# A change to a kernel

A Trainium2 kernel in Tile. Each change is traced through the code before it is run; then its result is given, and at the end why.

## The inputs

From the reference program:

~~~python
D_MODEL = 2048
BATCH = 1
SEQ = 256
DEPTH = 1
CHUNK = 64
MEM_LEN = 256
D_MIX = D_MODEL
D_POOL = D_MIX // 2
POOL_WINDOWS = (2, 4, 8, 16)
N_POOL_GROUPS = len(POOL_WINDOWS)
POOL_GROUP = D_POOL // N_POOL_GROUPS
D_GLA = D_MIX - D_POOL
GLA_HEADS = 4
GLA_DV = D_GLA // GLA_HEADS
GLA_DK = GLA_DV // 2
D_GLA_K = GLA_HEADS * GLA_DK
GLA_GATE_RANK = 16
GLA_GATE_TEMP = 16.0
XATTN_HEADS = 4
XATTN_HEAD_DIM = D_MODEL // XATTN_HEADS
D_FF = ((8 * D_MODEL // 3 + 255) // 256) * 256
RMS_EPS = 1e-6
IN_SPLITS = (D_POOL,
             D_POOL + D_GLA_K,
             D_POOL + 2 * D_GLA_K,
             D_POOL + 2 * D_GLA_K + D_GLA,
             D_POOL + 2 * D_GLA_K + 2 * D_GLA)
IN_COLS = D_POOL + 2 * D_GLA_K + 2 * D_GLA + GLA_GATE_RANK
kernel_name = "hymba_pool_gla_macaron_memxattn"
_drawn_inputs = setup_inputs
def setup_inputs(seed: int = 0) -> dict:
    key = jax.random.key(seed)
    ks = jax.random.split(key, 32)
    def dense(k, shape, fan_in):
        return jax.random.normal(k, shape, jnp.float32) * (fan_in ** -0.5)
    def gain(k, shape):
        return 1.0 + 0.02 * jax.random.normal(k, shape, jnp.float32)
    L = DEPTH
    return {
        "x": jax.random.normal(ks[0], (BATCH, SEQ, D_MODEL), jnp.float32),
        "mem": jax.random.normal(ks[1], (BATCH, MEM_LEN, D_MODEL), jnp.float32),
        "ffn1_norm": gain(ks[2], (L, D_MODEL)),
        "ffn1_w_gate": dense(ks[3], (L, D_MODEL, D_FF), D_MODEL),
        "ffn1_w_up": dense(ks[4], (L, D_MODEL, D_FF), D_MODEL),
        "ffn1_w_down": dense(ks[5], (L, D_FF, D_MODEL), D_FF),
        "mix_norm": gain(ks[6], (L, D_MODEL)),
        "w_in": dense(ks[7], (L, D_MODEL, IN_COLS), D_MODEL),
        "pool_w": dense(ks[8], (L, N_POOL_GROUPS, POOL_GROUP, POOL_GROUP), POOL_GROUP),
        "pool_scale": 1.0 + 0.1 * jax.random.normal(ks[9], (L, D_POOL), jnp.float32),
        "gla_w_a2": dense(ks[10], (L, GLA_GATE_RANK, D_GLA_K), GLA_GATE_RANK),
        "gla_b_a": 0.1 * jax.random.normal(ks[11], (L, D_GLA_K), jnp.float32),
        "gla_head_norm": gain(ks[12], (L, D_GLA)),
        "w_out": dense(ks[13], (L, D_MIX, D_MODEL), D_MIX),
        "xattn_norm": gain(ks[14], (L, D_MODEL)),
        "mem_norm": gain(ks[15], (L, D_MODEL)),
        "xattn_w_q": dense(ks[16], (L, D_MODEL, D_MODEL), D_MODEL),
        "xattn_w_kv": dense(ks[17], (L, D_MODEL, 2 * D_MODEL), D_MODEL),
        "xattn_w_o": dense(ks[18], (L, D_MODEL, D_MODEL), D_MODEL),
        "ffn2_norm": gain(ks[19], (L, D_MODEL)),
        "ffn2_w_gate": dense(ks[20], (L, D_MODEL, D_FF), D_MODEL),
        "ffn2_w_up": dense(ks[21], (L, D_MODEL, D_FF), D_MODEL),
        "ffn2_w_down": dense(ks[22], (L, D_FF, D_MODEL), D_FF),
        "final_norm": gain(ks[23], (D_MODEL,)),
    }
def setup_inputs(seed=0):
    import zlib
    import numpy as np
    out = dict(_drawn_inputs(seed))
    spreads = {}
    factors = {'ffn1_norm': 5.649,
     'mix_norm': 3.272,
     'gla_b_a': 3.692,
     'gla_head_norm': 8.0,
     'xattn_norm': 8.0,
     'mem_norm': 8.0,
     'ffn2_norm': 21.445,
     'final_norm': 8.263}
    for name, (base, spread) in spreads.items():
        noise = np.random.default_rng([zlib.crc32(name.encode()), seed]).standard_normal(out[name].shape)
        drawn = base * np.exp(spread * noise) if base else spread * noise
        out[name] = __import__('jax').numpy.asarray(drawn.astype(out[name].dtype))
    for name, factor in factors.items():
        out[name] = (out[name] * factor).astype(out[name].dtype)
    return out
~~~

## The kernel

This version passes the check below. Parts that the changes do not touch are left out, as marked.

~~~python
from contextlib import ExitStack
import concourse.bass as bass
import concourse.tile as tile
from concourse import mybir
from concourse.masks import make_identity
F32 = mybir.dt.float32
F32R = mybir.dt.float32r
AF = mybir.ActivationFunctionType
ALU = mybir.AluOpType
AX = mybir.AxisListType
PSUM = bass.MemoryType.PSUM
P = 128
D = 2048
S = 256
M = 256
FF = 5632
KT = D // P
NB = 512
CH = 64
H = 4
DK = 128
DV = 256
EPS = 1e-6
XHD = D // H
WINDOWS = (2, 4, 8, 16)
PAD = 16
G_FFN1, G_MIX, G_X, G_MEM, G_FFN2, G_PS, G_HN, G_BA, G_END = 0, 16, 32, 48, 64, 80, 88, 96, 100
class Stream:
    AHEAD = 2
    RAW = 3
    FIRST = 4
    def __init__(self):
        self.items = []
        self.units = []
        self.pending = []
    def _flush(self):
        due = [f for n, f in self.pending if n <= 0]
        self.pending = [(n, f) for n, f in self.pending if n > 0]
        self.items += [(None, f) for f in due]
# ... lines 40 to 51 stand in the diff
                f()
                continue
# ... lines 54 to 59 stand in the diff
            f(*w.pop(u))
def build(ctx, tc, I, out):
    nc = tc.nc
    st = Stream()
    head = ctx.enter_context(tc.tile_pool(name="head", bufs=1))
    main = ctx.enter_context(tc.tile_pool(name="main", bufs=1))
    wpool = ctx.enter_context(tc.tile_pool(name="wpool", bufs=1))
    const = ctx.enter_context(tc.tile_pool(name="const", bufs=1))
    tmp = ctx.enter_context(tc.tile_pool(name="tmp", bufs=1))
    psum = ctx.enter_context(tc.tile_pool(name="psum", bufs=4, space=PSUM))
    scope = {"stack": None}
    def open_scope(name):
        def f():
            scope["stack"] = ExitStack()
            scope["pool"] = scope["stack"].enter_context(
                tc.tile_pool(name=name, bufs=1, reuse_waits="tile")
            )
        return f
    def close_scope():
        scope["stack"].close()
        scope["stack"] = None
    def ptile(name):
        return psum.tile([P, 2, NB], F32, tag="ps", name=name)
    def four(ps):
        return ps.rearrange("p a (b c) -> p (a b) c", c=S)
    cnt = [0]
    def uid(s):
# ... lines 87 to 95 stand in the diff
        for s in shape[1:]:
            n *= s
        t = pool.tile([shape[0], -(-n // LINE) * LINE], dt, tag=tag, name=name, bufs=bufs)[:, :n]
        if len(shape) == 3:
            t = t.rearrange("p (a b) -> p a b", b=shape[2])
        elif len(shape) == 4:
            t = t.rearrange("p (a b c) -> p a b c", b=shape[2], c=shape[3])
# ... lines 103 to 122 stand in the diff
    sums = ctl("sums", [P, 2])
    chain = ctl("chain", [P, 2, 8])
    X = main.tile([P, 2, D], F32, tag="X", name="X")
    xs = main.tile([P, KT, 2, S], F32R, tag="xs", name="xs")
# ... lines 127 to 129 left out
    def bc(r, n=2):
        return r.unsqueeze(1).to_broadcast([P, n, r.shape[1]])
    def f32(ap):
        return ap.bitcast(F32)
    def rsqrt(dst, sums, n, w):
        v, r = chain[:, 0, :w], chain[:, 1, :w]
        nc.vector.tensor_scalar(
            out=v, in0=sums, scalar1=0.25 / n, scalar2=0.25 * EPS, op0=ALU.mult, op1=ALU.add
# ... lines 138 to 140 left out
        if w == 1:
            nc.vector.tensor_scalar(
                out=v, in0=v, scalar1=dst, scalar2=r, op0=ALU.mult, op1=ALU.add
            )
        else:
            nc.vector.tensor_tensor(out=v, in0=v, in1=dst, op=ALU.mult)
# ... lines 147 to 153 stand in the diff
        nc.tensor.matmul(ps[:, t * P : (t + 1) * P], ones, d, start=True, stop=True)
    def split_scaled(dst, kt, src, scale):
        hi = nc.scalar.activation(dst[:, kt, 0, :], src, AF.Copy, scale=scale)
        nc.vector.scalar_tensor_tensor(
            out=dst[:, kt, 1, :], in0=src, scalar=scale, in1=f32(dst[:, kt, 0, :]),
            op0=ALU.mult, op1=ALU.subtract,
        )
        return hi
    def split(hi, lo, src):
        nc.scalar.copy(hi, src)
        nc.vector.tensor_tensor(out=lo, in0=src, in1=f32(hi), op=ALU.subtract)
    def split_pair(dst, kt, src):
        split(dst[:, kt : kt + 2, 0, :], dst[:, kt : kt + 2, 1, :], src)
    def row_squares(src, c):
# ... lines 168 to 174 stand in the diff
        if spread_too:
            diag["R"] = [diagonal(Rcol[:, t : t + 1]) for t in range(2)]
    def spread_norm():
# ... lines 178 to 183 stand in the diff
        nc.scalar.copy(c, ps[:, :, S:])
        nc.vector.tensor_tensor(out=dst, in0=ps[:, :, :S], in1=c, op=ALU.add)
        if scale is not None:
            nc.vector.tensor_tensor(out=dst, in0=dst, in1=bc(scale), op=ALU.mult)
    def block_a(srcs, act, evict, delays=(0, 1)):
        n_k = 4 * len(srcs)
        held = {}
        def unit(gi):
            def fn(wh, wl):
                if gi == 0:
                    held["ps"] = [ptile(uid("pa")) for _ in range(2)]
                wh, wl = (w.rearrange("p (k n) -> p k n", n=NB) for w in (wh, wl))
                for kk in range(4):
                    k = 4 * gi + kk
                    last = k == n_k - 1
                    a = act[:, k]
                    for n in range(4):
                        ps = held["ps"][n // 2][:, n % 2, :]
                        cols = slice(n * P, (n + 1) * P)
                        parts = [(ps, wh[:, kk, cols], a.rearrange("p a b -> p (a b)")),
                                 (ps[:, S:], wl[:, kk, cols], a[:, 0, :])]
                        if last:
                            parts.reverse()
                        for i, (o, w, x) in enumerate(parts):
                            nc.tensor.matmul(
                                o, w, x, start=k == 0 and i == 0, stop=last and i == 1
                            )
            return fn
        for gi, src in enumerate(srcs):
# ... lines 213 to 215 left out
    def products(ps, act, k, h, wh, wl, first, last):
        tok = slice(h * P, (h + 1) * P)
        parts = [(act[:, k, 0, tok], wh), (act[:, k, 0, tok], wl), (act[:, k, 1, tok], wh)]
        for i, (a, w) in enumerate(parts):
            nc.tensor.matmul(ps, a, w, start=first and i == 0, stop=last and i == 2)
    def block_t(srcs, act, evict, delays=(0, 0)):
        n_k = 2 * len(srcs)
        held = {}
        def unit(gi):
            def fn(wh, wl):
                if gi == 0:
                    held["ps"] = [ptile(uid("pt")) for _ in range(2)]
                wh, wl = (w.rearrange("p (k j n) -> p k j n", j=2, n=NB) for w in (wh, wl))
                for j in range(2):
                    for kk in range(2):
                        k = 2 * gi + kk
                        for h in range(2):
                            products(held["ps"][j][:, h, :], act, k, h, wh[:, kk, j], wl[:, kk, j],
                                     k == 0, k == n_k - 1)
            return fn
        for gi, src in enumerate(srcs):
# ... lines 237 to 242 stand in the diff
        def unit(gi):
            def fn(wh, wl):
                if gi == 0:
                    held["ps"] = ptile(uid("pb"))
                wh, wl = (w.rearrange("p (k n) -> p k n", n=NB) for w in (wh, wl))
                for kk in range(4):
                    k = 4 * gi + kk
                    for h in range(2):
                        products(held["ps"][:, h, :], act, k, h, wh[:, kk], wl[:, kk],
                                 k == 0, k == n_k - 1)
            return fn
        for gi, src in enumerate(srcs):
            st.unit(src, unit(gi))
        st.op(lambda: evict(held["ps"]), delay)
    def wload(dst, w, k0, n, n0, cols=NB):
# ... lines 258 to 260 left out
    def wblock(w, n0, k0=0, nk=KT):
        def src(k):
# ... lines 263 to 265 left out
    def wwide(w, n0, k0=0, nk=KT):
        def src(k):
            def load(raw):
                raw = raw.rearrange("p (k n) -> p k n", n=2 * NB)
                if len(loaded) < 3:
                    for kk in range(2):
                        parts = (0, NB) if not loaded else (0,)
                        for c in parts:
                            n = 2 * NB // len(parts)
                            wload(raw[:, kk : kk + 1, c : c + n], w, k + kk, 1, n0 + c, n)
                            next(first_loads, None)
                else:
                    wload(raw, w, k, 2, n0, 2 * NB)
                loaded.append(1)
            return load
        return [src(k0 + k) for k in range(0, nk, 2)]
    def wtwo(wa, wb, n0, k0=0, nk=KT):
        def src(k):
            def load(raw):
                raw = raw.rearrange("p (k j n) -> p k j n", j=2, n=NB)
                for j, w in enumerate((wa, wb)):
# ... lines 287 to 293 stand in the diff
        for name, at, n in names:
            queue.dma_start(t[at : at + n, :], I[name].rearrange("o (k p) -> (o k) p", p=P))
    def turn_gains(lo, hi):
        ps = ptile(uid("pgain"))
        nc.tensor.transpose(ps[:, 0, :P], rows["gain"], ident)
        nc.vector.tensor_copy(gains[:, lo:hi], ps[:, 0, lo:hi])
    def load_x(c):
        cols = slice(c * S, (c + 1) * S)
        nc.sync.dma_start(X[:, :, cols], I["x"][0].rearrange("(h p) d -> p h d", p=P)[:, :, cols])
# ... lines 303 to 307 left out
    def x_chunk(c):
        v = ptile(uid("px"))[:, 0, :].rearrange("p (a b) -> p a b", a=2)
        k = 2 * c
        for j in range(2):
            for h in range(2):
                nc.tensor.transpose(
                    v[:, j, h * P : (h + 1) * P], X[:, h, (k + j) * P : (k + j + 1) * P], ident
                )
        for j in range(2):
            rows["hi", c] = split_scaled(xs, k + j, v[:, j, :], gcol(G_FFN1 + k + j))
    def x_squares(c):
        with tc.issue_after(rows["hi", c].ins):
            row_squares([X[:, h, c * S : (c + 1) * S] for h in range(2)], c)
    def more_gains():
        gain_columns(
            [("mix_norm", G_MIX, 16), ("xattn_norm", G_X, 16), ("mem_norm", G_MEM, 16),
# ... lines 324 to 331 stand in the diff
            nc.vector.scalar_tensor_tensor(
                out=x, in0=ps, scalar=scale, in1=x, op0=ALU.mult, op1=ALU.add
            )
        return evict
    def fold(c, gain):
        v = four(ptile(uid("px")))
# ... lines 338 to 343 left out
        for j in range(4):
            split_scaled(xs, 4 * c + j, v[:, j, :], gcol(gain + 4 * c + j))
        for h in range(2):
            q = tmp.tile([P, NB], F32, tag="j", name=uid("j"), bufs=2)
# ... lines 348 to 350 left out
    def into_x(w, act, scale, gain=None, k0=0, nk=KT, spread_too=True):
        for b in range(2):
            block_t(wwide(w, b * 2 * NB, k0, nk), act, residual(scale, b))
            if gain is not None:
# ... lines 355 to 375 stand in the diff
            v = four(ptile(uid("ph")))
            for i in range(4):
                for h in range(2):
                    nc.tensor.transpose(
                        v[:, i, h * P : (h + 1) * P], g[:, h, i * P : (i + 1) * P], ident
                    )
            split(ys[:, k : k + 4, 0, :], ys[:, k : k + 4, 1, :], v)
# ... lines 383 to 395 stand in the diff
    st.op(lambda: turn_gains(0, G_MIX))
    for c in range(8):
        st.op(lambda c=c: x_chunk(c), c - 1)
    for c in range(8):
        st.op(lambda c=c: x_squares(c), 6)
    st.op(lambda: finish_norm(8, False), 7)
    st.op(more_gains, 8)
# ... lines 403 to 417 stand in the diff
        return t[:, : 2 * (S + PAD)].rearrange("p (a b) -> p a b", a=2)
    def as_four(t):
        return t[:, : 4 * S].rearrange("p (a b) -> p a b", a=4)
    def ev_pool(b):
        def evict(p, ps):
            g = 2 * b + p
            w = WINDOWS[g]
# ... lines 425 to 431 stand in the diff
                nc.vector.tensor_tensor(
                    out=dst[:, :, lo:L], in0=src[:, :, lo:L], in1=src[:, :, lo - n : L - n], op=ALU.add
                )
                src, dst, other, n = dst, other, dst, 2 * n
            nc.vector.scalar_tensor_tensor(
                out=src[:, :, PAD : PAD + w - 1], in0=src[:, :, PAD : PAD + w - 1], scalar=float(w),
                in1=bc(invc[:, : w - 1]), op0=ALU.mult, op1=ALU.mult,
            )
            nc.vector.scalar_tensor_tensor(
                out=src[:, :, PAD:], in0=src[:, :, PAD:], scalar=1.0 / w, in1=u[:, :, PAD:],
                op0=ALU.mult, op1=ALU.subtract,
            )
            split_pair(ys, 8 + 2 * g, src[:, :, PAD:])
# ... lines 445 to 450 left out
    def pool_unit(wh, wl):
        wh, wl = (w.rearrange("p (g t d) -> p g t d", g=4, t=2) for w in (wh, wl))
        for g in range(4):
            ps = ptile(uid("pp"))
            for dt in range(2):
                parts = [(w, ct, a) for ct in range(2) for w, a in ((wh, 0), (wl, 0), (wh, 1))]
# ... lines 457 to 470 left out
    def split_a(w, raw):
        src = raw[:, : KT * 16].rearrange("p (k c) -> p k c", c=16)
# ... lines 473 to 475 left out
    def a_unit(w):
        ps = mix["pa"] = ptile(uid("pa"))
        w = w.rearrange("p (k c) -> p k c", c=P)
        for k in range(KT):
            nc.tensor.matmul(
                ps[:, 0, :], w[:, k, :], xs[:, k].rearrange("p a b -> p (a b)"),
                start=k == 0, stop=k == KT - 1,
            )
    def ev_a():
        ps = mix["pa"]
        c = ctile()
# ... lines 487 to 498 stand in the diff
            nc.scalar.activation(z[:, h, :], v[:, h, :], AF.Identity, bias=gcol(G_BA + h))
        nc.scalar.activation(e, z, AF.Abs)
        nc.scalar.activation(e, e, AF.Exp, scale=-1.0)
        nc.scalar.activation(e, e, AF.Ln, bias=1.0)
        nc.vector.scalar_tensor_tensor(
            out=z, in0=z, scalar=0.0, in1=e, op0=ALU.min, op1=ALU.subtract
# ... lines 505 to 511 stand in the diff
        E = mt("E", [P, 4 * 4])
        nc.scalar.activation(E, ends.rearrange("p a b -> p (a b)"), AF.Exp, scale=1.0 / 16)
        nc.vector.tensor_tensor(
            out=e.rearrange("p h (c t) -> p (h c) t", t=CH),
            in0=ends.to_broadcast([P, 16, CH]),
# ... lines 517 to 523 stand in the diff
        nc.vector.tensor_tensor(out=F[:, 0, :], in0=Ev[:, :, 1], in1=Ev[:, :, 2], op=ALU.mult)
        nc.vector.tensor_tensor(out=F[:, 1, :], in0=Ev[:, :, 2], in1=Ev[:, :, 3], op=ALU.mult)
        nc.vector.tensor_tensor(out=F[:, 2, :], in0=F[:, 0, :], in1=Ev[:, :, 3], op=ALU.mult)
    def ev_q(p, ps):
        if p == 0:
            mt("q", [P, H, S])
# ... lines 530 to 536 stand in the diff
            mt("k", [P, H, S])
        k = mix["k"][:, 2 * p : 2 * p + 2, :]
        joined(ps, k)
        nc.vector.tensor_tensor(out=k, in0=k, in1=mix["e"][:, 2 * p : 2 * p + 2, :], op=ALU.mult)
    block_a(wblock(w_in, 0), xs, ev_pool(0))
    block_a(wblock(w_in, NB), xs, ev_pool(1))
    st.unit(load_a, a_unit, split_a)
# ... lines 544 to 549 left out
        st.op(lambda g=g: pool_out(g))
    def ev_v(b):
        def evict(ps):
            if b == 0:
                mt("v", [P, 2, 2 * NB])
                s = mt("ST", [P, 2, S])
                nc.gpsimd.memset(s[64:128, 0, 0:CH], 0.0)
                nc.gpsimd.memset(s[64:128, 1, 2 * CH : 3 * CH], 0.0)
            for h in range(2):
                nc.scalar.activation(
                    mix["v"][:, h, b * NB : (b + 1) * NB], ps[:, h, :], AF.Copy, scale=Rcol[:, h : h + 1]
                )
# ... lines 562 to 567 left out
        at = (0, 3 * CH, 5 * CH)
# ... lines 569 to 576 left out
        ps = ptile(uid("pq"))
# ... lines 578 to 607 left out
    def head_norms(b):
# ... lines 609 to 618 left out
        mix["diag"] = [diagonal(r[:, i : i + 1]) for i in range(4)]
    def head_scale(b):
        ps = ptile(uid("ps"))
        for i in range(4):
            spread(ps[:, i // 2, :], i % 2, mix["diag"][i])
        for i in range(2):
            oz = mix["oz", b][:, 2 * i : 2 * i + 2, :]
            nc.vector.tensor_tensor(out=oz, in0=oz, in1=bc(ps[:, i, :S]), op=ALU.mult)
    def ev_g(b):
# ... lines 628 to 634 stand in the diff
                    out=t[:, vt, :], in0=mix["oz", b][:, 2 * p + vt, :], scalar=gcol(G_HN + 2 * h + vt),
                    in1=t[:, vt, :], op0=ALU.mult, op1=ALU.mult,
                )
            split_pair(ys, 8 + 2 * h, t)
        return evict
    for b in range(2):
        block_b(wblock(w_in, (4 + b) * NB), xs, ev_v(b))
# ... lines 642 to 646 left out
        st.op(lambda b=b: head_norms(b), 4)
        st.op(lambda b=b: head_scale(b), 5)
# ... lines 649 to 668 left out
    def mem_fold(c):
        v = four(ptile(uid("tm")))
        for j in range(4):
            for h in range(2):
                nc.tensor.transpose(
                    v[:, j, h * P : (h + 1) * P],
                    xa[f"mem{h}"][:, c * NB + j * P : c * NB + (j + 1) * P], ident,
                )
        for j in range(4):
            split_scaled(xs, 4 * c + j, v[:, j, :], gcol(G_MEM + 4 * c + j))
    st.op(mem_in, 2)
    st.op(mem_norm, 6)
    into_x(I["w_out"][0], ys, 1.0, G_X)
    w_q, w_kv, w_o = I["xattn_w_q"][0], I["xattn_w_kv"][0], I["xattn_w_o"][0]
# ... lines 683 to 689 stand in the diff
        if p == 0:
            xt("K", [P, 4, 2, M], F32R, tag="kv", bufs=2)
        t = ttile()
        joined(ps, t)
        split_pair(xa["K"], 2 * p, t)
    def ev_V(ps):
        V = xt("V", [P, 2, 2, XHD], F32R, tag="kv", bufs=2)
        split(V[:, :, 0, :], V[:, :, 1, :], ps)
    def logits(h):
        ps = ptile(uid("pl"))
        for t in range(2):
            tok = slice(t * P, (t + 1) * P)
            parts = [(d, a, b) for d in range(4) for a, b in ((0, 0), (0, 1), (1, 0))]
# ... lines 703 to 707 left out
        scale = XHD ** -0.5
# ... lines 709 to 721 left out
        ps = ptile(uid("pt"))
# ... lines 723 to 725 left out
                    ps[:, mtile, t * P : (t + 1) * P], xa["P"][:, t, mtile * P : (mtile + 1) * P], ident
# ... lines 727 to 729 left out
    def values(h):
        for p in range(2):
            ps = ptile(uid("pv"))
            for d in range(2):
                col = slice((2 * p + d) * P, (2 * p + d + 1) * P)
                parts = [(m, a, b) for m in range(2) for a, b in ((0, 0), (0, 1), (1, 0))]
# ... lines 736 to 741 left out
    for h in range(H):
        if h == H - 1:
            for c in range(4):
                st.op(lambda c=c: mem_fold(c), c + 2)
        block_a(wblock(w_q, h * NB), xs, ev_Q(h))
    for h in range(H):
        block_a(wblock(w_kv, h * NB), xs, ev_K)
        st.op(lambda h=h: logits(h), 2)
        st.op(lambda h=h: probs(h), 3)
# ... lines 751 to 761 stand in the diff
            down_end(wd, k0, nk)
        else:
            into_x(wd, ys, 0.5, None, k0, nk)
    def down_end(wd, k0, nk):
        acc_ps, kept = {}, []
        def mm(b, k, h, wh, wl):
            wh, wl = (w.rearrange("p (k j n) -> p k j n", j=2, n=NB) for w in (wh, wl))
            for j in range(2):
                nb = 2 * b + j
# ... lines 771 to 777 left out
        def unit(b, k):
            def fn(wh, wl):
                for h in range(2):
                    mm(b, k, h, wh, wl)
            return fn
        def end_unit(b):
            def fn(wh, wl):
                kept.append((wh, wl))
                mm(b, nk - 2, 0, wh, wl)
# ... lines 787 to 794 stand in the diff
            )
            nc.scalar.activation(o, xn, AF.Square, accum_out=ss[:, h, nb : nb + 1])
            if nb < 3 or h == 0:
                nc.gpsimd.tensor_tensor(out=o, in0=xn, in1=fin["gB"][:, cols], op=ALU.mult)
        def row_factor(h):
            nc.vector.tensor_reduce(out=sums[:, h : h + 1], in_=ss[:, h, :4], axis=AX.X, op=ALU.add)
            rsqrt(Rcol[:, h : h + 1], sums[:, h : h + 1], D, 1)
        def finish(h, c, engine=None):
            cols = slice(c * NB, (c + 1) * NB)
            x, o, r = fin[c][:, h, :], X[:, h, cols], Rcol[:, h : h + 1]
            if h == 1 and c == 3:
                nc.vector.scalar_tensor_tensor(
                    out=o, in0=o, scalar=r, in1=fin["gB"][:, cols], op0=ALU.mult, op1=ALU.mult
                )
            elif engine is nc.scalar:
                nc.scalar.activation(o, x, AF.Copy, scale=r)
            else:
                nc.vector.tensor_scalar_mul(o, x, r)
            nc.sync.dma_start(out[0, h * P : (h + 1) * P, cols], o)
        def second_half():
            row_factor(0)
            finish(0, 0, nc.scalar)
            finish(0, 3)
            mm(0, nk - 2, 1, *kept[0])
            finish(0, 1, nc.scalar)
            finish(0, 2)
            mm(1, nk - 2, 1, *kept[1])
            row_factor(1)
            for c in range(4):
                finish(1, c, nc.scalar if c == 1 else None)
        def ready_sqrt():
            tc.keep_in_program_order(nc.scalar.activation(sums, Rcol, AF.Sqrt))
        st.op(ready_sqrt, 8)
        for b in range(2):
            for i, src in enumerate(wwide(wd, b * 2 * NB, k0, nk - 2)):
                st.unit(src, unit(b, 2 * i))
        for b in range(2):
# ... lines 832 to 845 stand in the diff
        ]
        if own:
            own(parts[0], raw)
            return parts
        hi, lo = parts
        step = {0: NB, 1: 2 * NB, 2: 2 * NB}.get(u, 4 * NB)
        for c in range(0, 4 * NB, step):
            part = slice(c, c + step)
            split(hi[:, part], lo[:, part], raw[:, part])
        return hi, lo
    open_scope("s_ffn1")()
    load_x(0)
# ... lines 858 to 864 stand in the diff
        'ffn2_w_up', 'ffn2_w_down', 'final_norm']
_OUT = (1, S, D)
def program(shapes):
# ... lines 868 to 884 left out
~~~

## The check

Each version is built for the chip and then run in the instruction-level simulator with its race detector on. The run must end, and the outputs must be finite and agree with the reference within bounds. A version can fail by a data race, a semaphore race, a deadlock, NaN or inf, wrong values, a read of memory that it has not written, or a refusal by the build. The simulator fills memory that was never written with NaN and refuses most reads of bytes that still belong to an earlier tile. Tile gives a tile its slot at its first write; tiles of one tag take their slots in the order in which the code first writes them, while other ready work may be reordered; a deadlock over slots is found when the kernel is built.

## Change 1, to the kernel above

~~~diff
--- before.py
+++ after.py
@@ -40,12 +40,12 @@
     def op(self, f, after=0):
         self.pending.append((after, f))
         self._flush()
-    def unit(self, load, f, split=None):
+    def unit(self, load, f, split=None, prepare=None):
         self.items.append((len(self.units), f))
-        self.units.append((load, split))
+        self.units.append((load, split, prepare))
         self.pending = [(n - 1, h) for n, h in self.pending]
         self._flush()
-    def emit(self, load, split):
+    def emit(self, load, prepare, split):
         done, w = -1, {}
         for u, f in self.items:
             if u is None:
@@ -54,6 +54,8 @@
             ahead = 1 if u < self.FIRST else self.AHEAD
             while done < min(u + ahead, len(self.units) - 1):
                 done += 1
+                if done + 1 < len(self.units):
+                    prepare(done + 1, self.units[done + 1][2])
                 w[done] = split(done, self.units[done][1])
                 if done + self.RAW < len(self.units):
                     load(done + self.RAW)
@@ -87,9 +89,9 @@
         cnt[0] += 1
         return f"{s}{cnt[0]}"
     def ctile():
-        return tmp.tile([P, 2, S], F32, tag="c", name=uid("c"), bufs=2)
+        return scope["pool"].tile([P, 2, S], F32, tag="c", name=uid("c"), bufs=2)
     def ttile():
-        return tmp.tile([P, 2, S], F32, tag="t", name=uid("t"), bufs=3)
+        return scope["pool"].tile([P, 2, S], F32, tag="t", name=uid("t"), bufs=3)
     LINE = 32
     def whole_lines(pool, shape, dt, tag, name, bufs=1):
         n = 1
@@ -103,20 +105,14 @@
         return t
     def ctl(name, shape):
         return whole_lines(const, shape, F32, name, name)
-    ident = head.tile([P, 480], F32, tag="ident", name="ident")[:, :P]
+    ident = head.tile([P, P], F32, tag="ident", name="ident")
     make_identity(nc, ident)
     ones = const.tile([P, P], F32, tag="ones", name="ones")
     nc.vector.memset(ones, 1.0)
     invc = ctl("invc", [P, PAD])
     for t in range(PAD):
         nc.gpsimd.memset(invc[:, t : t + 1], 1.0 / (t + 1))
-    keep = const.tile([P, S], F32, tag="keep", name="keep")
-    nc.gpsimd.memset(keep, 1.0)
-    for c in range(S // CH):
-        nc.gpsimd.memset(keep[:, c * CH : c * CH + 1], 0.0)
     gains = ctl("gains", [P, G_END])
-    wa2 = const.tile([32, H * DK], F32, tag="wa2", name="wa2")
-    R = const.tile([P, S], F32, tag="R", name="R")
     Rcol = ctl("Rcol", [P, 2])
     Rm = ctl("Rm", [P, 2])
     ss = ctl("ss", [P, 2, 8])
@@ -147,7 +143,7 @@
             nc.vector.tensor_tensor(out=v, in0=v, in1=r, op=ALU.add)
         nc.vector.reciprocal(out=dst, in_=v)
     def diagonal(col):
-        d = tmp.tile([P, P], F32, tag="diag", name=uid("diag"), bufs=4)
+        d = scope["pool"].tile([P, P], F32, tag="diag", name=uid("diag"), bufs=4)
         nc.vector.tensor_scalar_mul(d, ident, col)
         return d
     def spread(ps, t, d):
@@ -168,7 +164,7 @@
         for h in range(2):
             j = tmp.tile([P, S], F32, tag="j", name=uid("j"), bufs=2)
             nc.scalar.activation(j, src[h], AF.Square, accum_out=ss[:, h, c : c + 1])
-    diag = {}
+    diag, rows = {}, {}
     def finish_norm(n, spread_too=True):
         nc.vector.tensor_reduce(out=sums, in_=ss[:, :, :n], axis=AX.X, op=ALU.add)
         rsqrt(Rcol, sums, D, 2)
@@ -178,6 +174,7 @@
         ps = ptile(uid("ps"))
         for t in range(2):
             spread(ps[:, 0, :], t, diag["R"][t])
+        R = rows["R"] = scope["pool"].tile([P, S], F32, tag="R", name=uid("R"))
         nc.vector.tensor_copy(R, ps[:, 0, :S])
     def joined(ps, dst, scale=None):
         c = ctile()
@@ -237,6 +234,114 @@
             st.unit(src, unit(gi))
         for j in range(2):
             st.op(lambda j=j: evict(j, held["ps"][j]), delays[j])
+    def part_sums(act, ext, i, g):
+        t = scope["pool"].tile([P, 4 * NB], F32, tag="T", name=uid("T"))
+        a = t[:, :NB].rearrange("p (k s) -> p k s", k=2)
+        e = t[:, NB : 2 * NB].rearrange("p (n s) -> p n s", n=4)
+        nc.vector.tensor_tensor(
+            out=a, in0=f32(act[:, 2 * g : 2 * g + 2, 0, :]), in1=f32(act[:, 2 * g : 2 * g + 2, 1, :]),
+            op=ALU.add,
+        )
+        a11, a21, a12, a22 = (a[:, k, h * P : (h + 1) * P] for k in range(2) for h in range(2))
+        nc.vector.tensor_tensor(out=e[:, 3], in0=a11, in1=a21, op=ALU.subtract)
+        nc.vector.tensor_tensor(out=e[:, 1], in0=a22, in1=a21, op=ALU.subtract)
+        nc.vector.scalar_tensor_tensor(
+            out=e[:, 2], in0=e[:, 1], scalar=-1.0, in1=a11, op0=ALU.mult, op1=ALU.subtract
+        )
+        nc.vector.tensor_tensor(out=e[:, 0], in0=a12, in1=e[:, 2], op=ALU.add)
+        split(ext[:, i, 0], ext[:, i, 1], e)
+    def add_weights(u, raw):
+        t = scope["pool"].tile([P, 4 * NB], F32, tag="T", name=f"T{u}")
+        w = raw.rearrange("p (b n) -> p b n", n=NB)
+        v = t.rearrange("p (b n) -> p b n", n=NB)
+        nc.vector.tensor_tensor(
+            out=v[:, 0:2], in0=w[:, 1:3], in1=w[:, 0:1].to_broadcast([P, 2, NB]), op=ALU.add
+        )
+        nc.vector.tensor_tensor(out=v[:, 2], in0=v[:, 0], in1=w[:, 2], op=ALU.add)
+        nc.vector.tensor_tensor(out=v[:, 3], in0=v[:, 2], in1=w[:, 3], op=ALU.add)
+        return t
+    def split_seven(u, raw, t):
+        th, tl = (
+            wpool.tile([P, 4 * NB], F32R, tag=n, name=f"{n}{u}", bufs=st.AHEAD + 1)
+            for n in ("wh", "wl")
+        )
+        split(th, tl, t)
+        rh, rl = (
+            scope["pool"].tile([P, 3 * NB], F32R, tag=n, name=f"{n}{u}") for n in ("xh", "xl")
+        )
+        split(rh, rl, raw[:, NB:])
+        return [x.rearrange("p (b n) -> p b n", n=NB) for x in (th, tl, rh, rl)]
+    def seven(banks, act, ext, i, g, first, later, weights):
+        th, tl, rh, rl = weights
+        k0, k1, lo, hi = 2 * g, 2 * g + 1, slice(0, P), slice(P, S)
+        a11, a12, a22 = ([act[:, k, p, t] for p in range(2)] for k, t in ((k0, lo), (k1, lo), (k1, hi)))
+        n4, n1, s2, s3 = ([ext[:, i, p, n] for p in range(2)] for n in range(4))
+        table = {
+            "P1": (a11, rh[:, 0], rl[:, 0]), "P3": (n4, rh[:, 1], rl[:, 1]),
+            "P2": (a12, rh[:, 2], rl[:, 2]), "P5": (n1, th[:, 0], tl[:, 0]),
+            "P7": (s3, th[:, 1], tl[:, 1]), "P6": (s2, th[:, 2], tl[:, 2]),
+            "P4": (a22, th[:, 3], tl[:, 3]),
+        }
+        order = ("P1", "P7", "P5", "P6", "P2", "P3", "P4") if first else (
+            "P1", "P2", "P3", "P7", "P5", "P6", "P4")
+        for n in order:
+            (a, b), wh, wl = table[n]
+            for j, (x, w) in enumerate(((a, wh), (a, wl), (b, wh))):
+                nc.tensor.matmul(
+                    banks[n], x, w, start=first and j == 0,
+                    stop=not later and n in ("P1", "P5", "P6", "P7") and j == 2,
+                )
+    def block_s(srcs, act, ext, pairs, evict, delays=(0, 0)):
+        held, n = {}, len(srcs)
+        def open_banks():
+            a, b, c, d = (ptile(uid("pt")) for _ in range(4))
+            held["ps"] = (d, c)
+            held["parts"] = (a, b)
+            held["banks"] = {
+                "P1": a[:, 0], "P6": a[:, 1], "P7": b[:, 0], "P5": b[:, 1],
+                "P2": c[:, 0], "P4": c[:, 1], "P3": d[:, 0],
+            }
+        def unit_s(g):
+            def fn(weights):
+                if g == pairs[0]:
+                    open_banks()
+                seven(held["banks"], act, ext, pairs.index(g), g, g == pairs[0], g != pairs[-1],
+                      weights)
+            return fn
+        def unit_p(g):
+            def fn(wh, wl):
+                wh, wl = (w.rearrange("p (k j n) -> p k j n", j=2, n=NB) for w in (wh, wl))
+                for j in (1, 0):
+                    for h in range(2):
+                        for kk in range(2):
+                            fresh = (j, h) == (0, 1) and g == min(set(range(n)) - set(pairs)) and kk == 0
+                            products(held["ps"][j][:, h, :], act, 2 * g + kk, h, wh[:, kk, j],
+                                     wl[:, kk, j], fresh, g == n - 1 and kk == 1)
+            return fn
+        def combine():
+            e = held["e"] = scope["pool"].tile([P, 4, NB], F32, tag="sg", name=uid("sg"), bufs=2)
+            a, b = held["parts"]
+            nc.scalar.copy(e[:, 0], a[:, 0])
+            nc.vector.tensor_tensor(out=e[:, 3], in0=a[:, 1], in1=e[:, 0], op=ALU.add)
+            nc.vector.tensor_tensor(
+                out=e[:, 1:3], in0=b, in1=e[:, 3:4].to_broadcast([P, 2, NB]), op=ALU.add
+            )
+            nc.vector.tensor_tensor(out=e[:, 3], in0=b[:, 1], in1=e[:, 1], op=ALU.add)
+        def join(j):
+            e = held["e"][:, 0:2] if j else held["e"][:, 2:4]
+            nc.vector.tensor_tensor(
+                out=e, in0=held["ps"][j], in1=e, op=ALU.add if j else ALU.subtract
+            )
+            evict(j, e)
+        for g, src in enumerate(srcs):
+            if g in pairs:
+                st.unit(src, unit_s(g), split_seven, add_weights)
+                if g == pairs[-1]:
+                    st.op(combine)
+            else:
+                st.unit(src, unit_p(g))
+        for j in (1, 0):
+            st.op(lambda j=j: join(j), delays[j])
     def block_b(srcs, act, evict, delay=0):
         n_k = 4 * len(srcs)
         held = {}
@@ -287,7 +392,6 @@
                     wload(raw[:, :, j, :], w, k, 2, n0)
             return load
         return [src(k0 + k) for k in range(0, nk, 2)]
-    rows = {}
     def gain_columns(names, queue):
         t = rows["gain"] = scope["pool"].tile([P, P], F32, tag="gain", name=uid("gain"), bufs=2)
         nc.vector.memset(t, 0.0)
@@ -324,8 +428,6 @@
              ("ffn2_norm", G_FFN2, 16), ("pool_scale", G_PS, 8), ("gla_head_norm", G_HN, 8),
              ("gla_b_a", G_BA, 4)], nc.sync,
         )
-        for i in range(2):
-            nc.sync.dma_start(wa2[16 * i : 16 * i + 16, :], I["gla_w_a2"][0])
     def residual(scale, b):
         def evict(j, ps):
             x = X[:, :, (2 * b + j) * NB : (2 * b + j + 1) * NB]
@@ -355,21 +457,39 @@
                 for j in range(2):
                     st.op(lambda c=2 * b + j: fold(c, gain), 1)
         if gain is not None:
-            st.op(lambda: finish_norm(4, spread_too), 1)
+            st.op(lambda: finish_norm(4, spread_too), 2)
             if spread_too:
-                st.op(spread_norm, 2)
+                st.op(spread_norm, 3)
     FF_PARTS = ((0, 4), (4, 4), (8, 3))
+    PAIRS = (0, 2, 4)
+    def pair_sums(g, delay):
+        def f():
+            if g == PAIRS[0]:
+                rows["xe"] = scope["pool"].tile(
+                    [P, len(PAIRS), 2, 4, P], F32R, tag="xe", name=uid("xe")
+                )
+            part_sums(xs, rows["xe"], PAIRS.index(g), g)
+        st.op(f, delay)
+    class Ext:
+        def __getitem__(self, i):
+            return rows["xe"][i]
     def ffn(wg, wu, wd, down):
         gate = {}
-        def ev_gate(j, ps):
-            g = gate[j] = scope["pool"].tile([P, 2, NB], F32, tag="sg", name=uid("sg"), bufs=4)
+        def hidden():
+            e = scope["pool"].tile([P, 4, NB], F32, tag="sg", name=uid("sg"), bufs=2)
+            return {0: e[:, 2:4], 1: e[:, 0:2]}
+        def ev_gate(j, c, fresh):
+            if fresh and fresh == 1 + j:
+                gate["new"] = hidden()
+            g = gate["new"][j] if fresh else c
+            gate[j] = g
             for h in range(2):
-                nc.scalar.activation(g[:, h, :], ps[:, h, :], AF.Silu, scale=Rcol[:, h : h + 1])
-        def ev_up(j, ps):
+                nc.scalar.activation(g[:, h, :], c[:, h, :], AF.Silu, scale=Rcol[:, h : h + 1])
+        def ev_up(j, c):
             g = gate[j]
             for h in range(2):
                 nc.vector.scalar_tensor_tensor(
-                    out=g[:, h, :], in0=ps[:, h, :], scalar=Rcol[:, h : h + 1], in1=g[:, h, :],
+                    out=g[:, h, :], in0=c[:, h, :], scalar=Rcol[:, h : h + 1], in1=g[:, h, :],
                     op0=ALU.mult, op1=ALU.mult,
                 )
         def turn(g, k):
@@ -383,13 +503,22 @@
         for lo, n in FF_PARTS:
             for b in range(0, n - 1, 2):
                 n0 = (lo + b) * NB
-                block_t(wwide(wg, n0), xs, ev_gate)
-                block_t(wwide(wu, n0), xs, ev_up)
+                if lo == b == 0:
+                    block_t(wwide(wg, n0), xs, lambda j, ps: ev_gate(j, ps, 1))
+                else:
+                    block_s(wwide(wg, n0), xs, Ext(), PAIRS, lambda j, c: ev_gate(j, c, 0))
+                block_s(wwide(wu, n0), xs, Ext(), PAIRS, ev_up)
+                held = {}
+                st.op(lambda held=held: held.update(gate))
+                wait = PAIRS[-1] + 2 if b + 2 < n - 1 else 1
                 for j in range(2):
-                    st.op(lambda j=j, b=b: turn(gate[j], 4 * (b + j)), 1)
+                    st.op(lambda j=j, b=b, held=held: turn(held[j], 4 * (b + j)), wait)
             if n % 2:
                 def both(j, ps):
-                    (ev_up if j else ev_gate)(0, ps)
+                    if j:
+                        ev_up(0, ps)
+                    else:
+                        ev_gate(0, ps, 1)
                 block_t(wtwo(wg, wu, (lo + n - 1) * NB), xs, both)
                 st.op(lambda n=n: turn(gate[0], 4 * (n - 1)), 1)
             down(wd, 4 * lo, 4 * n, lo + n == FF // NB)
@@ -403,15 +532,26 @@
     st.op(lambda: turn_gains(G_MIX, G_END), 20)
     def down_first(wd, k0, nk, last):
         into_x(wd, ys, 0.5, G_MIX if last else None, k0, nk)
+    for g in PAIRS:
+        pair_sums(g, 6)
     ffn(I["ffn1_w_gate"][0], I["ffn1_w_up"][0], I["ffn1_w_down"][0], down_first)
-    st.op(close_scope, 2)
-    st.op(open_scope("s_mix"), 2)
+    st.op(close_scope, 1)
+    st.op(open_scope("s_mix"), 1)
     w_in = I["w_in"][0]
     mix = {}
     def mt(name, shape, tag=None, bufs=1):
         t = whole_lines(scope["pool"], shape, F32, tag or name, uid(name), bufs)
         mix[name] = t
         return t
+    def mixer_constants():
+        keep = mt("keep", [P, S])
+        nc.gpsimd.memset(keep, 1.0)
+        for c in range(S // CH):
+            nc.gpsimd.memset(keep[:, c * CH : c * CH + 1], 0.0)
+        wa2 = mt("wa2", [32, H * DK])
+        for i in range(2):
+            nc.sync.dma_start(wa2[16 * i : 16 * i + 16, :], I["gla_w_a2"][0])
+    st.op(mixer_constants, 2)
     def m4():
         return scope["pool"].tile([P, 2 * 2 * (S + PAD)], F32, tag="m4", name=uid("m4"), bufs=3)
     def as_pad(t):
@@ -425,7 +565,7 @@
             u, s0, s1 = (as_pad(m4()) for _ in range(3))
             L = S + PAD
             nc.gpsimd.memset(u[:, :, :PAD], 0.0)
-            joined(ps, u[:, :, PAD:], R)
+            joined(ps, u[:, :, PAD:], rows["R"])
             src, dst, other, n = u, s0, s1, 1
             while n < w:
                 lo = 2 * n - 1
@@ -487,12 +627,12 @@
         t = mt("aT", [32, S])
         nc.scalar.copy(c[:32, 0, :], ps[:32, 0, S:])
         nc.vector.tensor_tensor(out=t, in0=ps[:32, 0, :S], in1=c[:32, 0, :], op=ALU.add)
-        nc.vector.tensor_tensor(out=t, in0=t, in1=R[:32, :], op=ALU.mult)
+        nc.vector.tensor_tensor(out=t, in0=t, in1=rows["R"][:32, :], op=ALU.mult)
     def decay():
         v = four(ptile(uid("pz")))
         for h in range(H):
             nc.tensor.matmul(
-                v[:, h, :], wa2[:, h * DK : (h + 1) * DK], mix["aT"], start=True, stop=True
+                v[:, h, :], mix["wa2"][:, h * DK : (h + 1) * DK], mix["aT"], start=True, stop=True
             )
         z, e, cum = (as_four(m4()) for _ in range(3))
         for h in range(H):
@@ -505,7 +645,7 @@
         )
         for h in range(H):
             nc.vector.tensor_tensor_scan(
-                out=cum[:, h, :], data0=keep, data1=z[:, h, :], initial=0.0,
+                out=cum[:, h, :], data0=mix["keep"], data1=z[:, h, :], initial=0.0,
                 op0=ALU.mult, op1=ALU.add,
             )
         ends = cum.rearrange("p h (c t) -> p (h c) t", t=CH)[:, :, CH - 1 : CH]
@@ -517,7 +657,7 @@
             in1=cum.rearrange("p h (c t) -> p (h c) t", t=CH), op=ALU.subtract,
         )
         nc.scalar.activation(e, e, AF.Exp, scale=1.0 / 16)
-        nc.gpsimd.tensor_tensor(out=e, in0=e, in1=bc(R, H), op=ALU.mult)
+        nc.gpsimd.tensor_tensor(out=e, in0=e, in1=bc(rows["R"], H), op=ALU.mult)
         mix["e"] = e
         Ev = E.rearrange("p (h c) -> p h c", c=4)
         F = mt("F", [P, 3, 4])
@@ -530,7 +670,7 @@
         q = mix["q"][:, 2 * p : 2 * p + 2, :]
         joined(ps, q)
         nc.vector.scalar_tensor_tensor(
-            out=q, in0=q, scalar=DK ** -0.5, in1=bc(R), op0=ALU.mult, op1=ALU.mult
+            out=q, in0=q, scalar=DK ** -0.5, in1=bc(rows["R"]), op0=ALU.mult, op1=ALU.mult
         )
     def ev_k(p, ps):
         if p == 0:
@@ -628,7 +768,7 @@
         def evict(p, ps):
             h = 2 * b + p
             t = ttile()
-            joined(ps, t, R)
+            joined(ps, t, rows["R"])
             nc.scalar.activation(t, t, AF.Silu)
             for vt in range(2):
                 nc.vector.scalar_tensor_tensor(
@@ -683,7 +823,7 @@
     def ev_Q(h):
         def evict(p, ps):
             t = ttile()
-            joined(ps, t, R)
+            joined(ps, t, rows["R"])
             split_pair(ys, 4 * h + 2 * p, t)
         return evict
     def ev_K(p, ps):
@@ -751,11 +891,11 @@
         block_b(wblock(w_kv, D + h * NB), xs, ev_V)
         st.op(lambda h=h: values(h), 1)
     into_x(w_o, ys, 1.0, G_FFN2, spread_too=False)
-    st.op(close_scope, 2)
-    st.op(open_scope("s_ffn2"), 2)
+    st.op(close_scope, 1)
+    st.op(open_scope("s_ffn2"), 1)
     fin = {}
     def last_gain():
-        fin["gB"] = scope["pool"].tile([P, D], F32, tag="gB", name="gB")
+        fin["gB"] = scope["pool"].tile([P, D], F32, tag="T", name="gB")
         nc.sync.dma_start(fin["gB"], I["final_norm"].partition_broadcast(P))
     def down_last(wd, k0, nk, last):
         if last:
@@ -787,8 +927,9 @@
             return fn
         def end_evict(nb, h):
             cols = slice(nb * NB, (nb + 1) * NB)
-            if h == 0:
-                fin[nb] = scope["pool"].tile([P, 2, NB], F32, tag="sg", name=uid("O"), bufs=4)
+            if h == 0 and nb % 2 == 0:
+                e = scope["pool"].tile([P, 4, NB], F32, tag="sg", name=uid("O"), bufs=2)
+                fin[nb], fin[nb + 1] = e[:, 0:2], e[:, 2:4]
             xn, o = X[:, h, cols], fin[nb][:, h, :]
             nc.vector.scalar_tensor_tensor(
                 out=xn, in0=acc_ps[nb][:, h, :], scalar=0.5, in1=xn, op0=ALU.mult, op1=ALU.add
@@ -832,14 +973,21 @@
             st.unit(wwide(wd, b * 2 * NB, k0 + nk - 2, 2)[0], end_unit(b))
         st.op(second_half)
     st.op(last_gain, 20)
+    for n, g in enumerate(PAIRS):
+        pair_sums(g, 3 + n)
     ffn(I["ffn2_w_gate"][0], I["ffn2_w_up"][0], I["ffn2_w_down"][0], down_last)
     st.op(close_scope)
-    raws = {}
+    raws, summed = {}, {}
+    def prepare(u, f):
+        if f:
+            summed[u] = f(u, raws[u])
     def load(u):
         raws[u] = wpool.tile([P, 4 * NB], F32, tag="raw", name=f"raw{u}", bufs=st.RAW)
         st.units[u][0](raws[u])
     def split_unit(u, own):
         raw = raws.pop(u)
+        if own is split_seven:
+            return [split_seven(u, raw, summed.pop(u))]
         parts = [
             wpool.tile([P, 4 * NB], F32R, tag=t, name=f"{t}{u}", bufs=st.AHEAD + 1)
             for t in (("wh",) if own else ("wh", "wl"))
@@ -858,7 +1006,7 @@
     gain_columns([("ffn1_norm", G_FFN1, 16)], nc.scalar)
     for u in range(st.RAW):
         load(u)
-    st.emit(load, split_unit)
+    st.emit(load, prepare, split_unit)
 _INS = ['x', 'mem', 'ffn1_norm', 'ffn1_w_gate', 'ffn1_w_up', 'ffn1_w_down', 'mix_norm', 'w_in',
         'pool_w', 'pool_scale', 'gla_w_a2', 'gla_b_a', 'gla_head_norm', 'w_out', 'xattn_norm',
         'mem_norm', 'xattn_w_q', 'xattn_w_kv', 'xattn_w_o', 'ffn2_norm', 'ffn2_w_gate',
~~~

### Trace

1. Hunks in order.
- `Stream.unit/emit`: gains `prepare`, called for `done + 1` before `split(done)`.
- `ctile`, `ttile`, `diagonal`: move to the scope pool. `ident` shrinks; `keep`, `wa2`, `R` leave `const`.
- `spread_norm`: R becomes a scope tile in `rows["R"]`.
- New `part_sums`, `add_weights`: tag "T", default bufs=1. `split_seven`: tags wh, wl, xh, xl. `seven`, `block_s`: four ptiles, eight banks.
- `rows` moves up; the `wa2` load leaves `more_gains`.
- `into_x`: finish_norm delay 1 to 2, spread_norm 2 to 3.
- `ffn`: `PAIRS`, tag "xe", "sg" as [P, 4, NB] with bufs=2, `held` dicts.
- Scope switches at delay 1; `mixer_constants` at 2; the mixer reads `rows["R"]`, `mix["wa2"]`, `mix["keep"]`.
- `last_gain`: gB goes from tag "gB" to tag "T". `end_evict`: O tiles are shared by pairs.
- ffn2 pair sums; `prepare`, `summed`, `split_unit`.

2. Algebra. `wwide` gives blocks w0..w3 = B11, B12, B21, B22. `e` holds e3 = a11-a21, e1 = a22-a21, e2 = a21-a22-a11, e0 = a12+e2. The weight sums are v0 = w0+w1, v1 = w0+w2, v2 = w0+w1+w2, v3 = all four. `join(1)`, h=0: P2+P1 = a12·w3 + a11·w1, correct. h=1: P4+P7+P6+P1 has w0 and w2 cancelling, leaving a21·w1 + a22·w3. `join(0)`, h=0: P3-(P5+P6+P1) = a11·w0 + a12·w2. h=1: 0-(P5+P7+P6+P1) = a21·w0 + a22·w2. All four are right.

3. PSUM flags. P1..P7 take seven different banks, each started by `start=first and j == 0`. The eighth, d[:,1], is started by `fresh` at j=0, h=1, g=1, kk=0, since `min(set(range(n)) - set(pairs))` is 1. The PSUM page of the Trainium skill says `first_mm` clears a whole bank over the written quadrants; with one group per bank nothing else is cleared. P1, P5, P6 and P7 stop at g=4, the rest at g=7. `combine` and `join` each have one PSUM input, the other being `e` in SBUF, and run on Vector or Scalar, so they are legal.

4. PSUM slots. A block takes all four ptiles at g=0. Could `turn` starve? With `wait` = 4+2 = 6 it is flushed after g=5 of the next gate block, and `combine`, which frees a and b, follows g=4. With wait 1 the next block is a `block_t` holding two ptiles. Two remain for `turn`.

5. "sg", two slots. The first gate (fresh) takes sg1 and the up `combine` takes sg2, finished at its joins. The b=2 gate `combine` takes sg3 in sg2's slot; `turn` then reads sg1; the next up `combine` takes sg4 in sg1's slot. `held.update(gate)` runs after the joins and before the next gate overwrites the dict. This closes.

6. Space in an ffn scope, per partition. wpool: raw 24576, wh and wl 49152. X 16384, xs 32768, ys taken as 32768 (its line is left out). sg 16384, T 8192, xe 3·2·4·128·4 = 12288, xh and xl 12288. gain 1024, ident 512, ones 512, j 4096, gains 512, six small controls 768. The sum is 212224, against about 212,800 usable. It fits by about 600 bytes, if the unseen lines hold nothing more. It fits only because gB no longer has its own 8192 bytes.

7. Scope moves. At delay 1 the folds for c=2,3 are pending earlier than `close_scope`, so they are emitted first, and they use `tmp`. finish_norm at 2 and spread_norm at 3 fall in the new scope; `ev_pool(0)` reads `rows["R"]` after four units. wa2 and keep are written at 2, before `decay`. Whether the mixer-to-attention switch fits the new delays lies in lines left out.

8. Tag "T", one slot, in ffn1. `pair_sums(g, 6)` flushes after unit 5. While unit 5 is handled, done reaches 7, so `prepare(8, ...)` has already written T8; its reader `split(th, tl, t)` is emitted at unit 6. The first part_sums tile must therefore wait for a reader later in the code. Is that a cycle? The split of T8 needs wh/wl slots that unit 5 frees and raw8, and nothing from part_sums. It can be moved ahead of the blocked write, so no cycle is forced.

9. "T" for weights. Pairs are g=0,2,4, so T(0) is split at done=0 before prepare(2) at done=1; at a block edge g=7 is not a pair. `raws[done + 1]` is already loaded, since loads run three ahead. These steps close.

10. "T" in ffn2 sums. The delays 3, 4 and 5 put the part sums after relative units 2, 3 and 4, where done is at most 6. Unit 8's T is prepared only at done=7. This closes.

11. "T" and gB. `fin["gB"] = scope["pool"].tile([P, D], F32, tag="T", name="gB")` is filled by the DMA in `last_gain`. The size matches: D = 4·NB = 2048. When is it written? `st.op(last_gain, 20)` stands at top level, before `ffn(I["ffn2_w_gate"]...)`, so it is flushed after 20 ffn2 units. Units 0-7 are the first gate, 8-15 the first up, 16-23 the b=2 gate. After unit 19 is the middle of the third block. T(20) was prepared at done=19 (unit 17) and split at unit 18, so gB can take the slot.

12. Who reads gB last? `nc.gpsimd.tensor_tensor(out=o, in0=xn, in1=fin["gB"][:, cols], ...)` in `end_evict`, and `finish(1, 3)` in `second_half`. Both belong to `down_end`, run for the last part (8, 3) only. gB holds the only "T" slot until then.

13. Who needs "T" after unit 19? Unit 24 is g=0 of the second up block. At done=23 (handled with unit 21) `prepare(24, add_weights)` allocates T24 in the same scope with tag "T", and its first write comes after gB's in code order. It waits for gB's release. gB's release waits for `finish(1, 3)`, which scales X by the row factor of the finished down projection. That projection reads ys, filled by `turn` from gates whose up product is unit 24's matmuls, which read the split of T24. The ring is T24 write, release of gB, `finish`, ys, unit 24, T24.

14. Can reordering break it? Tiles of one tag are first written in code order, so gB cannot slide behind the later T tiles, and no reader of gB is free of the ring. Unlike step 8, the later reader depends on the blocked write. Parts (4, 4) and (8, 3) would add more such T tiles.

15. O tiles: nb=0 allocates for 0,1 and nb=2 for 2,3, given h=0 evictions come in nb order; the calling lines are partly left out. There is no separate fault in the printed lines.

16. Weighing. The algebra, flags, PSUM and sg slots close. Space is tight but fits on the printed sizes. The slot cycle of steps 11-14 holds on every schedule and would be found when the kernel is built, so the forecast is a deadlock over tag "T".

Verdict before the run: it deadlocks (chance of passing: 4 in 100).

### Result

The version deadlocked.

~~~text
DeadlockException: Deadlock detected!
Tile raw273_10601 (needed by I-10602, InstDMACopy from kernel.py::363) is waiting for a slot of tag 'raw' of pool 'wpool' (bufs=3); all of that tag's slots are held by raw270_10477, raw271_10509, raw272_10545.
Tile T270_10537 (needed by I-10538, InstTensorTensor from kernel.py::257) is waiting for a slot of tag 'T' of pool 's_ffn2' (bufs=1); all of that tag's slots are held by gB_10503.
Tile xh272_10671 (needed by I-10673, InstTensorCopy from kernel.py::159) is waiting for a slot of tag 'xh' of pool 's_ffn2' (bufs=1); all of that tag's slots are held by xh270_10597.
If the tiles on a line above must be live at the same time, raise bufs= for their tag or give some of them another tag.
  line 1030, in kernel: nc = program({name: arrays[f"in_{name}"].shape for name in _INS})
  line 1023, in program: with tile.TileContext(nc, schedule_with_timeline_sim=True) as tc, ExitStack() as ctx:
~~~

## Trying a fix

Steps 11 to 14 found it: `T270_10537` is their T24, refused by `gB_10503`. `raw273` and `xh272` queue behind the stalled unit 270. The write of gB must follow the last weight sum; a second slot would not fit the space of step 6.

~~~diff
--- before.py
+++ after.py
@@ -900,4 +900,5 @@
     def down_last(wd, k0, nk, last):
         if last:
+            st.op(last_gain)
             down_end(wd, k0, nk)
         else:
@@ -973,5 +974,4 @@
             st.unit(wwide(wd, b * 2 * NB, k0 + nk - 2, 2)[0], end_unit(b))
         st.op(second_half)
-    st.op(last_gain, 20)
     for n, g in enumerate(PAIRS):
         pair_sums(g, 3 + n)
~~~

`down_last` queues gB after every `block_s` unit of ffn2, so no "T" tile is first written behind it, and each earlier one is read without any product of gB. Ten down units precede the two end units, whose evictions first read gB. No space is added. The remaining risk is a fault that the deadlock hid: a numerical bound, or a wait in the left-out lines of `down_end`. Chance of passing: 83 in 100.

The patched version passed the check.

The pass confirms that the late gB write breaks the ring and that the check finds no second fault; the patched version was not run on a chip. The patch cures the fault, giving up an early fetch of gB. "The write of gB must follow" is true of the code order only within tag "T"; the "xe" slot, 12288 bytes, looks usable too, untested. Where evictions first read gB rests on left-out lines.

## Why change 1 failed

The rule comes from the check's description, the code and the message: one slot, first writes in code order, release after the last reader. So a tile kept to the end must be the last of its tag, or no reader of it may depend on a later one. The kernel before the change also had `st.op(last_gain, 20)`; the separate tag "gB" protected it.

On a chip. The build stops while the instructions are being ordered, so no program exists and nothing reaches a chip.

The trace in hindsight. Steps 11 to 14 decided it, and the run of the failing version bears them out. One link of step 13 needs care. The last part's down projection reads the `ys` of part (8, 3), while unit 24's product fills the `ys` of part (0, 4). The dependence reaches `finish(1, 3)` through X, to which every part's down projection is added, so the ring holds.

The build's ordering got past ffn1, so step 8's T8 against `part_sums` made no cycle. The pass of the patched version bears out the outcome of steps 2 and 3, which the first run did not reach, and that of steps 6, 7 and 15, which rested partly on left-out lines. The trace named no second fault, and none showed.

To carry over. When a long-lived tile is moved onto a single-slot tag to save space, list the tiles of that tag that come after it in code order and check that no reader of the long-lived tile depends on any of them.
